# A change to a kernel

A Trainium2 kernel in raw Bass. Each change is traced through the code before it is run; then its result is given, and at the end why.

## The inputs

From the reference program:

~~~python
D_MODEL = 1024
BATCH = 1
SEQ = 256
DEPTH = 1
RET_HEADS = 8
RET_HEAD_DIM = 128
RET_WIDTH = RET_HEADS * RET_HEAD_DIM
RET_CHUNK = 128
ROPE_BASE = 10000.0
GN_EPS = 1e-5
POOL_WINDOWS = (2, 4, 8, 16)
POOL_GROUPS = len(POOL_WINDOWS)
POOL_WIDTH = D_MODEL
POOL_GROUP = POOL_WIDTH // POOL_GROUPS
N_BRANCHES = 2
IN_WIDTH = 4 * RET_WIDTH + POOL_WIDTH + N_BRANCHES * D_MODEL
N_EXPERTS = 32
TOP_K = 4
D_FF = D_MODEL
SWIGLU_ALPHA = 1.702
SWIGLU_LIMIT = 7.0
EXPERT_BLOCK = 128
PLE_DIM = 256
RMS_EPS = 1e-6
kernel_name = "hybrid_retention_pool_moe_block"
_drawn_inputs = setup_inputs
def setup_inputs(seed: int = 0) -> dict:
    key = jax.random.key(seed)
    ks = jax.random.split(key, 24)
    f32 = jnp.float32
    nrm = lambda k, shape, scale: jax.random.normal(k, shape, f32) * scale
    L = DEPTH
    return {
        "x": nrm(ks[0], (BATCH, SEQ, D_MODEL), 1.0),
        "p": nrm(ks[1], (DEPTH, BATCH, SEQ, PLE_DIM), 1.0),
        "positions": jnp.broadcast_to(jnp.arange(SEQ, dtype=jnp.int32)[None], (BATCH, SEQ)),
        "g_mix_norm": 1.0 + nrm(ks[2], (L, D_MODEL), 0.05),
        "w_in": nrm(ks[3], (L, D_MODEL, IN_WIDTH), D_MODEL ** -0.5),
        "g_ret_norm": 1.0 + nrm(ks[4], (L, RET_WIDTH), 0.05),
        "w_pool": nrm(ks[5], (L, POOL_GROUPS, POOL_GROUP, POOL_GROUP), POOL_GROUP ** -0.5),
        "pool_scale": 1.0 + nrm(ks[6], (L, POOL_WIDTH), 0.05),
        "w_branch": nrm(ks[7], (L, N_BRANCHES, RET_WIDTH, D_MODEL), RET_WIDTH ** -0.5),
        "w_out": nrm(ks[8], (L, D_MODEL, D_MODEL), D_MODEL ** -0.5),
        "g_ffn_norm": 1.0 + nrm(ks[9], (L, D_MODEL), 0.05),
        "w_router": nrm(ks[10], (L, D_MODEL, N_EXPERTS), D_MODEL ** -0.5),
        "b_router": nrm(ks[11], (L, N_EXPERTS), 0.01),
        "w_gate_up": nrm(ks[12], (L, N_EXPERTS, D_MODEL, 2 * D_FF), D_MODEL ** -0.5),
        "b_gate_up": nrm(ks[13], (L, N_EXPERTS, 2 * D_FF), 0.01),
        "w_down": nrm(ks[14], (L, N_EXPERTS, D_FF, D_MODEL), D_FF ** -0.5),
        "b_down": nrm(ks[15], (L, N_EXPERTS, D_MODEL), 0.01),
        "g_ple_norm": 1.0 + nrm(ks[16], (L, D_MODEL), 0.05),
        "w_ple_gate": nrm(ks[17], (L, D_MODEL, D_MODEL), D_MODEL ** -0.5),
        "w_ple_proj": nrm(ks[18], (L, PLE_DIM, D_MODEL), PLE_DIM ** -0.5),
        "g_final": 1.0 + nrm(ks[19], (D_MODEL,), 0.05),
    }
def setup_inputs(seed=0):
    import zlib
    import numpy as np
    out = dict(_drawn_inputs(seed))
    spreads = {}
    factors = {'b_gate_up': 8.0, 'b_down': 8.0, 'g_ple_norm': 7.371}
    for name, (base, spread) in spreads.items():
        noise = np.random.default_rng([zlib.crc32(name.encode()), seed]).standard_normal(out[name].shape)
        drawn = base * np.exp(spread * noise) if base else spread * noise
        out[name] = __import__('jax').numpy.asarray(drawn.astype(out[name].dtype))
    for name, factor in factors.items():
        out[name] = (out[name] * factor).astype(out[name].dtype)
    return out
~~~

## The kernel

This version passes the check below. Parts that the changes do not touch are left out, as marked.

~~~python
from contextlib import ExitStack
import concourse.bass as bass
from concourse import mybir
F32 = mybir.dt.float32
F32R = mybir.dt.float32r
I32 = mybir.dt.int32
ALU = mybir.AluOpType
ACT = mybir.ActivationFunctionType
AX = mybir.AxisListType
P = 128
SEQ, D = 256, 1024
TILES = SEQ // P
KD = D // P
HEADS = 8
N_EXPERTS, TOP_K = 32, 4
WINDOWS = (2, 4, 8, 16)
BLOCK = 64
BLOCKS_MAX = SEQ // BLOCK
RMS_EPS, GN_EPS = 1e-6, 1e-5
LIMIT, ALPHA = 7.0, 1.702
BIG = 3.0e38
TWO_PI_HI, TWO_PI_MID = 6.28125, 0.0019350051879882812
TWO_PI_LO = 6.283185307179586 - TWO_PI_HI - TWO_PI_MID
# ... lines 24 to 29 stand in the diff
POOL_CHUNK = 2 * POOL_AFTER
BRANCH, OUT = len(COLUMN_BLOCKS), len(COLUMN_BLOCKS) + 4
MIXER_BLOCKS = OUT + 2
MIXER_CHUNKS = 2 * MIXER_BLOCKS + 1
PARTS = 4
PIECE = 2 * N
PIECES = 6
PAIRS = N_EXPERTS // 2
UNITS = 2
UP_ROWS, DOWN_ROWS = 1, 2
UPS, DOWNS = 2 * KD // UNITS, KD // UNITS
PER_TURN = UPS + DOWNS
PLACES = SLOTS // UNITS
FINE = 2 * KD
# ... lines 44 to 47 left out
BIGS = (PAIRS - 1) * PER_TURN + DOWNS
ALL_USED = FINE + BIGS
ROUTE_TURN, BIAS_TURN, EMBED_TURN, DRAIN_TURN = 7, 8, 9, 12
PLE_BLOCK = MIXER_BLOCKS
PROJ_UNIT, P_UNIT = 18, 19
PLE_RAW = (4, 5, 16, 17)
LAST_DOWN = (0, 1, 2, 3, 12, 13, 14, 15)
# ... lines 55 to 102 left out
def ahead(block):
    return min(PARTS * (block + 1) + PIECES, PARTS * MIXER_BLOCKS)
# ... lines 105 to 115 left out
G_MIX, G_RET, G_POOL, G_FFN, G_PLE = (KD * i for i in range(5))
# ... lines 117 to 143 left out
def build(nc, t):
    ctx = ExitStack()
    with ctx:
        def sem(name):
            return ctx.enter_context(nc.semaphore(name))
        def sb(name, shape, over=None, before=0):
            views = []
            if over:
                with ExitStack() as freed:
                    if before:
                        freed.enter_context(nc.sbuf_tensor(name + "_before", [P, before], F32))
                    for n, part in over:
                        views.append(freed.enter_context(nc.sbuf_tensor(n, part, F32R)))
            return [ctx.enter_context(nc.sbuf_tensor(name, shape, F32))] + views
# ... lines 158 to 163 left out
        B = {i: sb(f"B{i}", [P, 2048])[0] for i in (0, 1)}
        for unit, which in enumerate(MIXER_BUFFERS, MIXER_SLOTS + PIECES):
            B[which] = ring[:, unit, :]
        hT = B["hT"].rearrange("p (k s) -> p k s", k=KD)
        const, = sb("const", [P, N_CONST])
        vecs, = sb("vecs", [P, VEC_COLUMNS])
        small, = sb("small", [P, 64])
        late, = sb("late", [P, 2 * D])
        bias_split = ctx.enter_context(nc.sbuf_tensor("bias_split", [P, 2 * D], F32R))
# ... lines 173 to 177 left out
        tail_parts = (over_0, over_1)
        ps = ctx.enter_context(nc.psum_tensor("ps", [P, 8, N], F32))
# ... lines 180 to 182 left out
        def rows(buf, width=D):
            return buf[:, 0:TILES * width].rearrange("p (t n) -> p t n", t=TILES)
        def cols(buf):
            return buf[:, :].rearrange("p (k s) -> p k s", k=KD)
        q, ret = rows(B[0]), rows(B[0])
        k = rows(B[1])
        scoresT = B[1][:, D:2 * D].rearrange("p (c n) -> p c n", c=TILES)
# ... lines 190 to 207 left out
        scratch = B[8][:, D:2 * D]
        hg = B[0][:, 0:D].rearrange("p (k s) -> p k s", k=KD)
        gate, up, slot_rows = B[0][:, D:2 * D], B[1][:, 0:D], B[1][:, 0:D]
# ... lines 211 to 213 left out
        actT = B[1][:, D:2 * D].rearrange("p (k s) -> p k s", k=KD)
# ... lines 215 to 232 left out
        w_router = piece(KD * N_EXPERTS).rearrange("p (k e) -> p k e", k=KD)
# ... lines 234 to 240 left out
        p_in = ring[:, P_UNIT, 0:TILES * SEQ].rearrange("p (t n) -> p t n", t=TILES)
        w_proj = ring[:, PROJ_UNIT, :].rearrange("p (c n) -> p c n", c=2)
        ple = rows(ring[:, PROJ_UNIT, :])
        b_down = late[0:N_EXPERTS, 0:D]
        g_final = late[:, D:2 * D]
        last_actT = ring[:, P_UNIT, 0:D]
        tail_scratch = ring[:, LAST_DOWN[4], 0:D]
        result = rows(B[0])
# ... lines 249 to 254 stand in the diff
        bias_loaded, bias_hi, bias_ready = map(sem, ("bias_loaded", "bias_hi", "bias_ready"))
        router_loaded, late_loaded = sem("router_loaded"), sem("late_loaded")
        p_loaded, proj_loaded, stored = map(sem, ("p_loaded", "proj_loaded", "stored"))
        vec_order = sem("vec_order")
        mixer_loaded = [sem(f"mixer_loaded{i}") for i in range(MIXER_SLOTS)]
        hi_ready, lo_ready = sem("hi_ready"), sem("lo_ready")
        first_hi, first_lo = sem("first_hi"), sem("first_lo")
        piece_used = sem("piece_used")
        hT_hi, ypT_hi, yrT_hi, mT_hi = map(sem, ("hT_hi", "ypT_hi", "yrT_hi", "mT_hi"))
        out_first_tile = sem("out_first_tile")
        pool_projected = sem("pool_projected")
        blank_ready = sem("blank_ready")
# ... lines 267 to 273 stand in the diff
        rotated, qkT_psum, qkT_ready, kz_ready = map(sem, ("rotated", "qkT_psum", "qkT_ready", "kz_ready"))
        ret_psum, scores_ready, kv_ready, ret_read = map(sem, ("ret_psum", "scores_ready", "kv_ready", "ret_read"))
        square_in, squared, sig_g = sem("square_in"), sem("squared"), sem("sig_g")
        pool_psum, mixT_ready, ypT_ready = map(sem, ("pool_psum", "mixT_ready", "ypT_ready"))
        yret_ready, yrT_psum, yrT_ready = map(sem, ("yret_ready", "yrT_psum", "yrT_ready"))
        branch_read, mT_psum, mT_ready, x_ready = map(sem, ("branch_read", "mT_psum", "mT_ready", "x_ready"))
        logits_psum, exp_in, exp_ready = map(sem, ("logits_psum", "exp_in", "exp_ready"))
        mask_ready, comb_ready, route_psum, route_ready = map(sem, ("mask_ready", "comb_ready", "route_psum", "route_ready"))
        bias_psum, bias_read, ple_read = map(sem, ("bias_psum", "bias_read", "ple_read"))
        pT_psum, pT_ready, ple_psum = sem("pT_psum"), sem("pT_ready"), sem("ple_psum")
        gate_sig, out_ready = sem("gate_sig"), sem("out_ready")
        first = ExpertSemaphores(sem, "first")
        more = ExpertSemaphores(sem, "more")
        more.pair_done, more.order = sem("more_pair_done"), sem("more_order")
        used = first.chunk_used
        loaded = [sem(f"loaded{i}") for i in range(PLACES)]
        fine_loaded = mixer_loaded + [sem(f"fine_loaded{i}") for i in range(MIXER_SLOTS, FINE)]
        held_actT = {DRAIN_TURN: ring[:, P_UNIT, D:2 * D], PAIRS - 1: last_actT}
        first_loaded = loaded[0:2]
        half_down = sem("half_down")
        last_rows = sem("last_rows")
        xT_or_gate_loaded = [sem(f"xT_or_gate_loaded{i}") for i in range(PARTS)]
        block = ctx.enter_context(nc.Block())
        def two_banks(b):
            return ps[:, b:b + 2, :].rearrange("p b n -> p (b n)")
        def bank_cols(b, n=KD):
# ... lines 300 to 311 left out
        def is_last_down(s, pair, down):
            return s is first and down and pair == PAIRS - 1
        def chunk_number(pair, q, down):
            turn = pair + 1 if down else pair
            if turn == PAIRS:
                return (PAIRS - 1) * PER_TURN + q
# ... lines 318 to 328 left out
        def up_weights(s, pair, h, c):
            if is_fine(s, pair):
                return fine_place(FINE_UNITS[2 * c + h])
            side = h if s is first else 0
            return place(place_of(s, pair, c, False))[:, side * SLOT:(side + 1) * SLOT]
        def down_weights(s, pair, h, c):
            row = 2 * (c % DOWN_ROWS) + (h if s is first else 0)
            return place(place_of(s, pair, c // DOWN_ROWS, True))[:, row * D:(row + 1) * D]
# ... lines 337 to 344 left out
        def piece_of(p):
            at = PLE_RAW[p // 2 - 2 * PLE_BLOCK] if p >= PARTS * PLE_BLOCK else chunk_of(p) % MIXER_SLOTS
            return ring[:, at, (p % 2) * PIECE:(p % 2 + 1) * PIECE]
        def split_of(p):
            return w_split[:, p % PIECES, :, :]
        def piece_loaded(eng, p):
            if p >= PARTS * PLE_BLOCK:
                eng.wait_ge(xT_or_gate_loaded[p // 2 - 2 * PLE_BLOCK], 32)
# ... lines 353 to 392 left out
        def more_pairs(name, eng, body, skipped, before=None):
# ... lines 394 to 410 left out
        def _(sp):
# ... lines 412 to 421 left out
            def load_first(start, end, signal):
                block = t["mixer"][0].rearrange("p n -> (p n)")[P * start:P * end].rearrange("(p n) -> p n", p=P)
                sp.dma_start(ring[:, 0, start:end], block).then_inc(signal, 16)
# ... lines 425 to 440 left out
            def load_half(pair, q, down):
                g = chunk_number(pair, q, down)
                if g >= len(LATE_PLACES):
                    sp.wait_ge(used, RING.free_at[g])
# ... lines 445 to 447 left out
            def load_two(pair, q, down):
                g = chunk_number(pair, q, down)
                sp.wait_ge(used, RING.free_at[g])
# ... lines 451 to 462 left out
            def load_embedding():
                sp.wait_ge(used, RING.retired[1])
# ... lines 465 to 470 left out
            def wait_for_piece(unit):
                piece = PARTS * MIXER_BLOCKS - 1 - (PARTS * MIXER_BLOCKS - 1 - (unit - MIXER_SLOTS)) % PIECES
                sp.wait_ge(piece_used, piece + 1)
# ... lines 474 to 477 left out
            sp.wait_ge(piece_used, PARTS * (BRANCH + 3))
# ... lines 479 to 501 left out
            def body(j, e, low):
                pair, side = (e >> 1).with_bounds(min_val=0, max_val=PAIRS - 1), (e & 1).with_bounds(min_val=0, max_val=1)
# ... lines 504 to 519 left out
            def load_last_down(c):
                g = chunk_number(PAIRS - 1, c // 2, True)
                sp.wait_ge(used, RING.free_at[g])
                at = RING.place[g]
                to = place(at)[:, c % 2 * 2 * D:(c % 2 + 1) * 2 * D].rearrange("p (h n) -> p h n", h=2)
                signal = late_load[c // 2][0] if c % 2 else loaded[at]
                sp.dma_start(to, t["down"][PAIRS - 1, c // 4, :, c % 4]).then_inc(signal, 16)
            for turn in range(2, PAIRS):
# ... lines 528 to 531 left out
                if turn == DRAIN_TURN:
                    sp.wait_ge(route_ready, 1)
                    more_pairs("sp", sp, body, skipped, before=(used, used_down(first, DRAIN_TURN - 1)))
            for c in range(KD):
                load_last_down(c)
            for at, unit in enumerate(PLE_RAW):
                sp.wait_ge(used, RING.raw_free[at])
                sp.dma_start(ring[:, unit, :], t["mixer"][MIXER_CHUNKS + at]).then_inc(xT_or_gate_loaded[at], 16)
            for i in range(TILES):
                sp.wait_ge(scaled, i + 1)
# ... lines 542 to 544 left out
        @block.tensor
        def _(pe):
            def mm(out, lhsT, rhs, start, stop):
                return pe.matmul(out, lhsT, rhs, start=start, stop=stop, skip_group_check=True)
# ... lines 549 to 555 left out
            def transpose16(src, done, free=None):
                for j in range(KD // 2):
# ... lines 558 to 561 left out
            def products(piece, part, i, parts, n_bank):
                hi, lo = parts
                split = split_of(piece)
                out, tokens = ps[:, n_bank + i, :], slice(i * P, (i + 1) * P)
                for kk in range(2):
                    c, columns = 2 * part + kk, slice(kk * N, (kk + 1) * N)
                    mm(out, hi[:, c, tokens], split[:, 0, columns], c == 0, False)
                    mm(out, hi[:, c, tokens], split[:, 1, columns], False, False)
                    last = mm(out, lo[:, c, tokens], split[:, 0, columns], False, c == KD - 1)
                return last
            def project(block, parts, n_bank, ready=None, which=range(PARTS)):
                for part in which:
                    if ready:
                        pe.wait_ge(*ready(part))
                    pe.wait_ge(lo_ready, PARTS * block + part + 1)
                    products(PARTS * block + part, part, 0, parts, n_bank)
                    products(PARTS * block + part, part, 1, parts, n_bank).then_inc(piece_used, 1)
            def first_products():
                hi, lo = hT_parts
                split = split_of(0)
                for c in range(2):
                    columns = slice(c * N, (c + 1) * N)
                    tokens = [slice(i * P, (i + 1) * P) for i in range(TILES)]
# ... lines 585 to 589 left out
                    for i in range(TILES):
                        mm(ps[:, i, :], hi[:, c, tokens[i]], split[:, 0, columns], c == 0, False)
# ... lines 592 to 595 left out
                    for i in range(TILES):
                        mm(ps[:, i, :], hi[:, c, tokens[i]], split[:, 1, columns], False, False)
                    pe.wait_ge(hT_ready, c + 1)
                    for i in range(TILES):
                        last = mm(ps[:, i, :], lo[:, c, tokens[i]], split[:, 0, columns], False, False)
                last.then_inc(piece_used, 1)
            def project_by_tile(block, parts, n_bank, first_done):
                for part in range(PARTS):
# ... lines 604 to 611 stand in the diff
                    mm(ps[:, n, :], sel[0:2 * N_EXPERTS, :], bias_all[:, n * N:(n + 1) * N], True, False)
            pe.wait_ge(blank_ready, 1)
            for _ in range(WARM_UP):
                mm(ps[:, 6, 0:P], blank, blank, True, True)
            def column_block(j):
                if j >= 2:
                    pe.wait_ge(*block_read(j - 2))
                if j == 0:
                    first_products()
                    project(j, hT_parts, 0, lambda part: (hT_ready, 2 * part + 2), range(1, PARTS))
                else:
                    project(j, hT_parts, 2 * (j % 2))
            def scores(g):
# ... lines 625 to 630 left out
                for c in range(TILES):
                    for i in range(4):
                        h = 4 * g + i
                        last = mm(ps[:, 4 + c, i * P:(i + 1) * P], kT[:, h, c * P:(c + 1) * P],
# ... lines 635 to 638 left out
                for i in range(4):
                    h = 4 * g + i
                    last = mm(ps[:, 6, i * P:(i + 1) * P], k[:, 0, h * P:(h + 1) * P],
                              v[:, 0, h * P:(h + 1) * P], True, True)
                last.then_inc(ret_psum, 1)
            def inner(g):
                pe.wait_ge(scores_ready, 2 * g + 2)
                for c in range(TILES):
                    for i in range(4):
                        h = 4 * g + i
                        last = mm(ps[:, 4 + c, i * P:(i + 1) * P], scoresT[:, c, i * P:(i + 1) * P],
# ... lines 650 to 652 left out
                for i in range(4):
                    h = 4 * g + i
                    last = mm(ps[:, 7, i * P:(i + 1) * P], qT[:, h, P:2 * P], kv[:, i * P:(i + 1) * P], True, True)
                last.then_inc(ret_psum, 1)
            def pool_mix():
                pe.wait_ge(ret_read, 2)
                for j in range(4):
                    for kk in range(2):
# ... lines 661 to 664 left out
                        mm(out[:, 0:P], uc[0], const[:, m:m + P], True, True)
                        mm(out[:, P:2 * P], uc[0], const[:, m + P:m + 2 * P], True, False)
                        last = mm(out[:, P:2 * P], uc[1], const[:, m + 2 * P:m + 3 * P], False, True)
                    last.then_inc(pool_psum, 1)
            def pool_project():
# ... lines 670 to 672 left out
                for m in range(KD):
                    for kk in range(2):
                        last = mm(ps[:, 4 + m // 2, (m % 2) * SEQ:(m % 2 + 1) * SEQ],
# ... lines 676 to 709 left out
            for unit in range(4):
# ... lines 711 to 714 left out
                if unit == 0:
                    pe.wait_ge(ypT_ready, KD)
# ... lines 717 to 720 left out
            def finish_by_tile(half, n):
# ... lines 722 to 728 left out
                pe.wait_ge(x_ready, TILES)
                for j in range(2):
                    transpose_bank(x, 4 + j, j, xT_psum)
                for part, piece in pieces:
                    products(piece, part, 1, mergedT_parts, 2 * n).then_inc(piece_used, 1)
            for turn in range(4):
# ... lines 735 to 738 left out
                for which in range(2):
# ... lines 740 to 743 left out
                    products(piece, part, 1, mergedT_parts, 2 * n).then_inc(piece_used, 1)
# ... lines 745 to 756 left out
            for i in range(TILES):
                pe.wait_ge(x_ready, TILES + i + 1)
# ... lines 759 to 765 left out
            for c in range(4, KD):
                if c % 2 == 0:
                    pe.wait_ge(hT_ready, KD + c // 2 - 1)
# ... lines 769 to 780 left out
            mm(ps[:, 4, N_EXPERTS:2 * N_EXPERTS], ones, mask[:, 0, :], False, True).then_inc(route_psum, 1)
# ... lines 782 to 828 left out
            def scatter(s, pair):
                pe.wait_ge(s.st_ready, pair + 1)
                pe.wait_ge(s.os_ready, pair + 1)
                for i in range(4):
                    n, tile = i // 2, i % 2
                    mm(ps[:, SUM_BANKS[i], :], scatterT[:, tile * P:(tile + 1) * P],
                       slot_rows[:, n * N:(n + 1) * N], True, True).then_inc(s.scattered, 1)
# ... lines 836 to 870 left out
            def pair_turn(turn, is_first=False):
# ... lines 872 to 885 left out
                if turn == PAIRS - 1:
# ... lines 887 to 894 left out
                lhsT = held_actT[turn - 1].rearrange("p (k s) -> p k s", k=KD) if drained else actT
                down(first, turn - 1, 4, lhsT)
            def late_down(pair, lhsT, chunks, bank):
                for c in chunks:
                    for h in range(2):
                        down_ready(pe, first, pair, h, c)
                    both(first, pair, down_weights, lhsT, c, D, bank, c % DOWN_ROWS == DOWN_ROWS - 1)
# ... lines 902 to 922 left out
            for turn in range(2, PAIRS):
# ... lines 924 to 938 left out
            pe.wait_ge(first.actT_ready, 2 * (PAIRS - 1))
            late_down(PAIRS - 2, actT, range(4), 4)
            act_to_width(first, PAIRS - 1, 6)
            scatter_weights(first, PAIRS - 2)
            late_down(PAIRS - 2, actT, range(4, KD), 4)
            pe.wait_ge(first.actT_ready, 2 * PAIRS)
            scatter(first, PAIRS - 2)
            last_lhsT = last_actT.rearrange("p (k s) -> p k s", k=KD)
            late_down(PAIRS - 1, last_lhsT, range(4), 0)
            scatter_weights(first, PAIRS - 1)
            late_down(PAIRS - 1, last_lhsT, range(4, 6), 0)
            for c in (6, 7):
                down_ready(pe, first, PAIRS - 1, 0, c)
            for n in range(2):
                for c in (6, 7):
                    for h in range(2):
                        last = mm(ps[h * BLOCK:(h + 1) * BLOCK, n, :], last_lhsT[:, c, h * BLOCK:(h + 1) * BLOCK],
                                  down_weights(first, PAIRS - 1, h, c)[:, n * N:(n + 1) * N], False, c == KD - 1)
                        if n and h and c == KD - 1:
                            last.then_inc(used, 1)
                if n == 0:
# ... lines 960 to 966 stand in the diff
                else:
                    pe.wait_ge(first.os_ready, PAIRS)
                mm(ps[:, SUM_BANKS[i], :], scatterT[:, tile * P:(tile + 1) * P],
                   slot_rows[:, n * N:(n + 1) * N], True, True).then_inc(first.scattered, 1)
            def turn_half(n):
# ... lines 972 to 982 stand in the diff
            def step(ins):
                own[0] += 1
                ins.then_inc(mean_square, 1)
                pool.wait_ge(mean_square, own[0])
            def root(dst, src, n, eps):
                step(nc.gpsimd.tensor_scalar(dst, src, 1.0 / n, eps, ALU.mult, ALU.add))
                nc.gpsimd.tensor_tensor(dst, dst, exponent[:, 0:dst.shape[1]], ALU.pow).then_inc(rstd_ready, 1)
            step(nc.gpsimd.memset(exponent, -0.5))
            pool.wait_ge(ss_ready, TILES)
            root(rstd, ss, D, RMS_EPS)
            pool.wait_ge(var_ready, 1)
            root(var, var, P, GN_EPS)
            pool.wait_ge(ss_ready, TILES * 3)
            step(nc.gpsimd.tensor_tensor(ss, ss_half[:, 0, :], ss_half[:, 1, :], ALU.add))
            root(rstd, ss, D, RMS_EPS)
            pool.wait_ge(ss_ready, TILES * 4)
            root(rstd, ss, D, RMS_EPS)
            pool.wait_ge(half_squares, TILES)
            step(nc.gpsimd.tensor_scalar(ss, ss_half[:, 0, :], RMS_EPS, None, ALU.add))
# ... lines 1002 to 1007 stand in the diff
            e = act_eng
            e.dma_start(vecs[:, :], t["vectors"]).then_inc(vec_loaded, 16)
            e.dma_start(xT[:, 0:2, :], t["xT"][0]).then_inc(xT_or_gate_loaded[0], 16)
            e.dma_start(const[:, 0:EARLY], t["const"][:, 0:EARLY]).then_inc(early_loaded, 16)
            e.wait_ge(mean_square, 1)
            nc.scalar.activation(small[:, 14:15], exponent[:, 0:1], ACT.Copy)
            split = [0]
            def split_hi(end):
                for p in range(split[0], end):
                    if p % 2 == 0:
                        piece_loaded(e, p)
                    if p >= PIECES:
                        e.wait_ge(piece_used, p - PIECES + 1)
                    nc.scalar.copy(split_of(p)[:, 0, :], piece_of(p)).then_inc(hi_ready, 1)
                split[0] = max(end, split[0])
            def high(parts, psum, n, g, done, bank=4, blocks=range(KD)):
                for c in blocks:
                    if c % 2 == 0:
                        e.wait_ge(psum, n + c // 2 + 1)
                    nc.scalar.activation(parts[0][:, c, :], ps[:, bank + c // 2, (c % 2) * SEQ:(c % 2 + 1) * SEQ], ACT.Copy,
                                         scale=vecs[:, g + c:g + c + 1]).then_inc(done, 1)
            def high_x(c):
                nc.scalar.activation(hT_parts[0][:, c, :], xT[:, c, :], ACT.Copy,
                                     scale=vecs[:, G_MIX + c:G_MIX + c + 1]).then_inc(hT_hi, 1)
# ... lines 1032 to 1035 left out
            nc.scalar.copy(split_of(0)[:, 0, 0:N], piece_of(0)[:, 0:N]).then_inc(first_hi, 1)
            high_x(1)
            e.wait_ge(first_loaded[1], 16)
            nc.scalar.copy(split_of(0)[:, 0, N:], piece_of(0)[:, N:]).then_inc(hi_ready, 1)
            split[0] = 1
            for part in range(1, PARTS):
# ... lines 1042 to 1046 left out
                split_hi(part + 1)
            split_hi(ahead(-1))
            for i in range(TILES):
# ... lines 1050 to 1052 left out
                nc.scalar.activation(scratch, x[:, i, :], ACT.Square, accum_out=ss[:, i:i + 1]).then_inc(ss_ready, 1)
# ... lines 1054 to 1056 left out
            def copies_qk(n):
                for j in range(4):
                    e.wait_ge(qkT_psum, 4 * n + j + 1)
                    nc.scalar.copy((qT, kT)[n][:, 2 * j:2 * j + 2, :], bank_cols(4 + j, 2)).then_inc(qkT_ready, 1)
            def read_block(j, dst, func):
                n = j % 2
                split_hi(ahead(j))
                e.wait_ge(piece_used, PARTS * (j + 1))
                for i in range(TILES):
                    nc.scalar.activation(dst[:, i, n * N:(n + 1) * N], ps[:, 2 * n + i, :], func,
                                         scale=rstd[:, i:i + 1]).then_inc(read_act, 1)
            def read_kv(g):
                e.wait_ge(ret_psum, 5 * g + 3)
                nc.scalar.copy(kv, ps[:, 6, :]).then_inc(kv_ready, 1)
            for j in range(4):
                split_hi(ahead(j))
# ... lines 1073 to 1080 left out
            nc.scalar.copy(bias_all, bias_raw).then_inc(bias_hi, 1)
# ... lines 1082 to 1088 left out
            def silu_block(j):
                n = j % 2
                split_hi(ahead(j))
                e.wait_ge(piece_used, PARTS * (j + 1))
                for i in range(TILES):
                    nc.scalar.activation(silu_g[:, i, n * N:(n + 1) * N], ps[:, 2 * n + i, :], ACT.Sigmoid,
                                         scale=rstd[:, i:i + 1]).then_inc(sig_g, 1)
# ... lines 1096 to 1102 left out
            nc.scalar.activation(square, ret, ACT.Square).then_inc(squared, 1)
            read_block(10, gates[0], ACT.Sigmoid)
            for j in range(4):
                e.wait_ge(pool_psum, j + 1)
                nc.scalar.copy(mixedT[:, 2 * j:2 * j + 2, :], bank_cols(4 + j, 2)).then_inc(mixT_ready, 1)
            e.dma_start(w_router, t["w_router"][0].rearrange("(k p) n -> p k n", p=P)).then_inc(router_loaded, 16)
            e.dma_start(b_router, t["b_router"].to_broadcast([P, N_EXPERTS])).then_inc(router_loaded, 16)
            read_block(11, gates[0], ACT.Sigmoid)
            high(ypoolT_parts, pool_projected, 0, G_POOL, ypT_hi)
            read_block(12, gates[1], ACT.Sigmoid)
            read_block(13, gates[1], ACT.Sigmoid)
            high(yretT_parts, yrT_psum, 0, G_RET, yrT_hi)
            for j in range(4):
                split_hi(ahead(BRANCH + 2) if j < 2 else ahead(OUT))
                e.wait_ge(mT_psum, j + 1)
                nc.scalar.copy(mergedT_parts[0][:, 2 * j:2 * j + 2, :], bank_cols(4 + j, 2)).then_inc(mT_hi, 1)
            for c in range(4):
                if c % 2 == 0:
                    e.wait_ge(xT_psum, c // 2 + 1)
                nc.scalar.activation(hT[:, c, :], ps[:, 4 + c // 2, (c % 2) * SEQ:(c % 2 + 1) * SEQ], ACT.Copy,
                                     scale=vecs[:, G_FFN + c:G_FFN + c + 1]).then_inc(hT_first, 1)
            for n in range(2):
                for i in range(TILES):
                    e.wait_ge(x_ready, TILES * n + i + 1)
                    if n:
                        e.wait_ge(ss_ready, TILES + i + 1)
                    nc.scalar.activation(gate[:, i * N:(i + 1) * N], x[:, i, n * N:(n + 1) * N], ACT.Square,
                                         accum_out=ss_half[:, n, i:i + 1]).then_inc(ss_ready, 1)
            e.wait_ge(rstd_ready, 3)
            for i in range(TILES):
                nc.scalar.activation(xn[:, i, :], x[:, i, :], ACT.Copy, scale=rstd[:, i:i + 1]).then_inc(xn_ready, 1)
# ... lines 1134 to 1137 left out
            def sigmoid(s, pair):
                e.wait_ge(s.gate_ready, pair + 1)
                nc.scalar.activation(gate, gate, ACT.Sigmoid, scale=ALPHA).then_inc(s.sig_ready, 1)
            def read_actT(s, pair, bank=4):
                for half in range(2):
                    e.wait_ge(s.act_xposed, 2 * pair + half + 1)
                    nc.scalar.copy(B[1][:, D + half * N:D + (half + 1) * N], ps[:, bank + half, :]).then_inc(s.actT_ready, 1)
            def read_down(s, pair, bank=4):
                e.wait_ge(s.chunk_used, used_down(s, pair))
                nc.scalar.copy(slot_rows, two_banks(bank)).then_inc(s.os_ready, 1)
            def hold_actT(pair, bank):
                for half in range(2):
                    e.wait_ge(first.act_xposed, 2 * pair + half + 1)
                    nc.scalar.copy(held_actT[pair][:, half * N:(half + 1) * N], ps[:, bank + half, :]).then_inc(first.actT_ready, 1)
            def pair_turn(turn):
# ... lines 1153 to 1156 left out
                if turn == PAIRS - 1:
# ... lines 1158 to 1169 left out
            for turn in range(1, PAIRS):
# ... lines 1171 to 1173 left out
                    more_pairs("act", e, body, skipped)
                if turn == 1:
                    e.wait_ge(used, FINE)
                    e.dma_start(b_down, t["b_down"][0]).then_inc(late_loaded, 16)
                    e.dma_start(g_final, t["g_final"].unsqueeze(0).to_broadcast([P, D])).then_inc(late_loaded, 16)
                if turn == EMBED_TURN:
                    e.wait_ge(pT_psum, 1)
                    nc.scalar.copy(pT, bank_cols(3, 2)).then_inc(pT_ready, 1)
# ... lines 1182 to 1187 stand in the diff
                split_hi(PARTS * PLE_BLOCK + part + 3)
            for i in range(TILES):
                if i:
                    e.wait_ge(ss_ready, 3 * TILES + i)
                nc.scalar.activation(tail_scratch, x[:, i, :], ACT.Square, accum_out=ss[:, i:i + 1]).then_inc(ss_ready, 1)
            split_hi(PARTS * PLE_BLOCK + 2 * PARTS)
# ... lines 1194 to 1200 stand in the diff
                                     scale=rstd[:, i:i + 1]).then_inc(gate_sig, 1)
            def square_half(n, i):
                e.wait_ge(x_ready, 2 * TILES + 4 + 2 * n + i + 1)
                if n or i:
                    e.wait_ge(half_squares, 2 * n + i)
                nc.scalar.activation(tail_scratch[:, 0:N], x[:, i, n * N:(n + 1) * N], ACT.Square, scale=D ** -0.5,
                                     accum_out=ss_half[:, n, i:i + 1]).then_inc(half_squares, 1)
            def scale_first(i):
                e.wait_ge(scaled_gain, i + 1)
                e.wait_ge(rstd_ready, 5 + i)
                nc.scalar.activation(result[:, i, 0:N], result[:, i, 0:N], ACT.Copy, scale=rstd[:, i:i + 1]).then_inc(scaled, 1)
            gate_half(0, 0)
# ... lines 1213 to 1222 stand in the diff
            counts_of = {}
            order = [vec_order]
            def step(ins, s=None):
                s = s or order[0]
                c = counts_of.setdefault(id(s), Count())
                ins.then_inc(s, 1)
                c.n += 1
                dve.wait_ge(s, c.value())
# ... lines 1231 to 1236 left out
            split = [0]
            def split_lo(end):
                for p in range(split[0], end):
                    dve.wait_ge(hi_ready, p + 1)
                    hi, lo = split_of(p)[:, 0, :], split_of(p)[:, 1, :]
                    post(ve.tensor_tensor(lo, piece_of(p), hi.bitcast(F32), ALU.subtract), lo_ready)
                split[0] = max(end, split[0])
            def low(parts, g, high, n, done, bank=4, blocks=range(KD)):
                for c in blocks:
                    if c % 2 == 0:
                        dve.wait_ge(high, n + c + 2)
                    post(ve.scalar_tensor_tensor(parts[1][:, c, :], ps[:, bank + c // 2, (c % 2) * SEQ:(c % 2 + 1) * SEQ],
                                                 vecs[:, g + c:g + c + 1], parts[0][:, c, :].bitcast(F32),
                                                 ALU.mult, ALU.subtract), done)
            def low_x(c):
                dve.wait_ge(hT_hi, c + 1)
                post(ve.scalar_tensor_tensor(hT_parts[1][:, c, :], xT[:, c, :], vecs[:, G_MIX + c:G_MIX + c + 1],
                                             hT_parts[0][:, c, :].bitcast(F32), ALU.mult, ALU.subtract), hT_ready)
            def rotary_angles():
                step(ve.tensor_copy(pos, pos_int))
                dve.wait_ge(early_loaded, 16)
                step(ve.tensor_tensor(cos, const[:, INVF:INVF + 64].unsqueeze(1).to_broadcast([P, TILES, 64]), across(pos, 64), ALU.mult))
                step(ve.tensor_scalar(nsin, cos, 1.0 / 6.283185307179586, ROUND, ALU.mult, ALU.add))
                step(ve.tensor_scalar(nsin, nsin, ROUND, None, ALU.subtract))
                step(ve.scalar_tensor_tensor(angle, nsin, -TWO_PI_HI, cos, ALU.mult, ALU.add))
                step(ve.scalar_tensor_tensor(angle, nsin, -TWO_PI_MID, angle, ALU.mult, ALU.add))
                step(ve.scalar_tensor_tensor(angle, nsin, -TWO_PI_LO, angle, ALU.mult, ALU.add))
                step(ve.tensor_scalar(angle, angle, 3.1415925, -3.1415925, ALU.min, ALU.max))
                step(ve.scalar_tensor_tensor(turns, angle, -1.0, angle, ALU.mult, ALU.min))
                step(ve.tensor_scalar(turns, turns, 1.5707963267948966, None, ALU.add), angles_ready)
            def rotary_tables():
                dve.wait_ge(sin_ready, 2)
                dve.wait_ge(rstd_ready, 1)
                step(ve.tensor_tensor(both_tables, both_tables,
                                      rstd.unsqueeze(1).unsqueeze(3).to_broadcast([P, 2, TILES, 64]), ALU.mult))
                step(ve.tensor_scalar(nsin, sin, -1.0, None, ALU.mult))
            for c, after, done in ((0, first_hi, first_lo), (1, hi_ready, lo_ready)):
                columns = slice(c * N, (c + 1) * N)
                low_x(c)
                dve.wait_ge(after, 1)
                post(ve.tensor_tensor(split_of(0)[:, 1, columns], piece_of(0)[:, columns],
                                      split_of(0)[:, 0, columns].bitcast(F32), ALU.subtract), done)
            split[0] = 1
            for part in range(1, PARTS):
# ... lines 1281 to 1290 left out
            for j in range(4):
# ... lines 1292 to 1295 left out
                dve.wait_ge(piece_used, PARTS * (j + 1))
                for i in range(TILES):
                    src = heads4(ps[:, 2 * n + i, :])
                    step(ve.tensor_tensor(rot_a.rearrange("p (h f) -> p h f", f=64),
                                          ps[:, 2 * n + i, :].rearrange("p (h f) -> p h f", f=64),
                                          per_head(cos[:, i, :], 8), ALU.mult))
                    step(ve.tensor_tensor(heads4(rot_b)[:, :, 0, :], src[:, :, 1, :], per_head(nsin[:, i, :], 4), ALU.mult))
                    step(ve.tensor_tensor(heads4(rot_b)[:, :, 1, :], src[:, :, 0, :], per_head(sin[:, i, :], 4), ALU.mult), read_dve)
# ... lines 1304 to 1361 left out
            for unit in range(4):
                n, is_a = unit // 2, unit % 2
                split_lo(ahead(BRANCH + unit))
                dve.wait_ge(piece_used, PARTS * (BRANCH + unit + 1))
# ... lines 1366 to 1381 left out
            for n in range(2):
                for i in range(TILES):
                    if n and i == 0:
                        dve.wait_ge(out_first_tile, 1)
                    else:
                        dve.wait_ge(piece_used, PARTS * OUT + 6 + 2 * n)
# ... lines 1388 to 1461 left out
            def finish_activation(s, pair):
                dve.wait_ge(s.sig_ready, pair + 1)
                for half in range(2):
                    columns = slice(half * N, (half + 1) * N)
# ... lines 1466 to 1472 left out
            def accumulate(s, pair, which=range(4)):
                for i in which:
                    dve.wait_ge(s.scattered, 4 * pair + i + 1)
                    n, tile = i // 2, i % 2
                    z = x[:, tile, n * N:(n + 1) * N]
                    step(ve.tensor_tensor(z, z, ps[:, SUM_BANKS[i], :], ALU.add), s.acc_done)
# ... lines 1479 to 1482 left out
            def pair_turn(turn, is_first=False):
                prepares = turn not in (DRAIN_TURN, PAIRS - 1)
                if not is_first and turn != DRAIN_TURN + 1:
                    read_weights(first, turn - 2)
                    accumulate(first, turn - 2)
# ... lines 1488 to 1496 left out
            def read_ple():
                for i in range(4):
# ... lines 1499 to 1501 left out
                    step(ve.tensor_copy(ple[:, tile, n * N:(n + 1) * N], ps[:, i, :]), ple_read)
            def add_output_bias():
                for i in range(4):
# ... lines 1505 to 1507 left out
                    step(ve.tensor_tensor(z, z, ps[:, i, :], ALU.add), bias_read)
# ... lines 1509 to 1523 left out
            def body(j, e, low):
# ... lines 1525 to 1533 left out
                accumulate(more, j)
# ... lines 1535 to 1541 left out
            for turn in range(2, PAIRS):
# ... lines 1543 to 1548 left out
                    read_ple()
                if turn == DRAIN_TURN:
                    read_weights(first, turn - 1)
                    accumulate(first, turn - 1)
                    order[0] = more.order
                    more_pairs("dve", dve, body, skipped)
                    order[0] = vec_order
                    prepare(turn + 1)
            read_weights(first, PAIRS - 2)
# ... lines 1558 to 1568 stand in the diff
            own(x_ready).n += 4
            split_lo(PARTS * PLE_BLOCK + 2)
            for part in range(1, PARTS):
# ... lines 1572 to 1592 stand in the diff
    r = np.arange(P)
    c[:, IDENT:IDENT + P] = np.eye(P)
    c[:, INVF:INVF + 64] = np.power(np.float32(10000.0), -(np.arange(64, dtype=np.float32) / np.float32(64)))
    c[:, TRI:TRI + P] = r[:, None] < r[None, :]
    c[:, ONES:ONES + P] = 1.0
    c[:, IOTA:EYE] = np.arange(1, EYE - IOTA + 1)
    scale = float(P) ** -0.5
    log_gamma = np.log1p(-np.exp2(-5.0 - np.arange(HEADS)))
    for h in range(HEADS):
        d = r[None, :] - r[:, None]
        c[:, DMAT + h * P:DMAT + (h + 1) * P] = np.where(d >= 0, np.exp(log_gamma[h] * np.maximum(d, 0)) * scale, 0)
        c[:, ZETA + h] = np.exp(log_gamma[h] * (P - 1 - r)) * scale
# ... lines 1605 to 1614 left out
def vectors(inputs):
# ... lines 1616 to 1619 left out
    for i, name in enumerate(("g_mix_norm", "g_ret_norm", "pool_scale", "g_ffn_norm", "g_ple_norm")):
        words[:, KD * i:KD * (i + 1)] = words_of(name).reshape(KD, P).T
    words[:, POSITIONS:] = np.asarray(inputs["positions"][0], np.int32).reshape(TILES, P).T
    return words.view(np.float32)
def chunks(inputs):
    import numpy as np
    def halves(w, columns):
        block = w.reshape(2, KD // 2, P, -1)[:, :, :, columns]
        return [half.transpose(1, 0, 2).reshape(P, SLOT) for half in block]
    w_in, w_branch, w_out, w_gate = (np.asarray(inputs[n][0]) for n in ("w_in", "w_branch", "w_out", "w_ple_gate"))
    made = []
    for j, cb in enumerate(COLUMN_BLOCKS):
        if j == POOL_AFTER:
            made.append(np.asarray(inputs["w_pool"][0]).reshape(KD, P, SEQ).transpose(1, 0, 2).reshape(P, SLOT))
        made += halves(w_in, slice(cb * N, (cb + 1) * N))
    width = [slice(n * N, (n + 1) * N) for n in range(2)]
# ... lines 1636 to 1642 left out
    first = made[0]
# ... lines 1644 to 1646 left out
def by_pairs(w, rows):
    import numpy as np
    w = np.asarray(w).reshape(PAIRS, 2, KD // rows, rows, P, -1)
    return np.ascontiguousarray(w.transpose(0, 2, 4, 3, 1, 5))
def kernel(**inputs):
# ... lines 1652 to 1657 left out
    arrays["in_xT"] = np.ascontiguousarray(inputs["x"][0].T.reshape(PARTS, 2, P, SEQ).transpose(0, 2, 1, 3))
# ... lines 1659 to 1661 left out
    tensors["y"] = nc.dram_tensor("out_y", (1, SEQ, D), F32, kind="ExternalOutput").ap()
    build(nc, tensors)
    return run_bass_kernel_spmd(nc, [arrays], core_ids=[0]).results[0]["out_y"]
~~~

## The check

Each version is built for the chip and then run in the instruction-level simulator with its race detector on. The run must end, and the outputs must be finite and agree with the reference within bounds. A version can fail by a data race, a semaphore race, a deadlock, NaN or inf, wrong values, a read of memory that it has not written, or a refusal by the build. The simulator fills memory that was never written with NaN and refuses most reads of bytes that still belong to an earlier tile. The race detector takes semaphore waits and drains, with what follows from them, as order. Queue order serves between TensorE's matmuls and transposes, except in the row-tile case below; on another engine it does not order a compute instruction's write after an earlier compute instruction's read, whatever the distance. It also counts as data races, when nothing orders them, two engines on one PSUM bank and 32-partition quadrant, reads included; two matmuls from different row tiles of one tiling mode into one bank and quadrant; and two Pool instructions in which different Q7 cores both read or both write the same 16 partitions, the cores being counted from each operand's start partition. A wait on an engine's compute instruction covers its earlier compute instructions. Most reads of SBUF or PSUM bytes last written under another tensor's name are refused, padding included.

## Change 1, to the kernel above

~~~diff
--- before.py
+++ after.py
@@ -24,6 +24,8 @@
 ROUND = 12582912.0
 SLOTS, SLOT = 20, 2048
 N = 512
+QUARTER = N // 2
+SIDE_BANKS = (7, 0)
 COLUMN_BLOCKS = [0, 1, 2, 3, 4, 5, 8, 9, 6, 7, 10, 11, 12, 13]
 POOL_AFTER = 12
 MIXER_SLOTS = 6
@@ -249,6 +251,7 @@
         ple_gate = B[1][:, :].rearrange("p (h t n) -> p h t n", h=2, t=TILES)
         pos, ss, rstd, neg, tot = (small[:, 2 * i:2 * i + 2] for i in range(5))
         ss_half = small[:, 10:10 + 2 * TILES].rearrange("p (n t) -> p n t", n=2)
+        ss_side = small[:, 15:16]
         mean, var, exponent = (small[:, i:i + 16] for i in (16, 32, 48))
         x_loaded = [sem(f"x_loaded{i}") for i in range(TILES)]
         vec_loaded, early_loaded, const_loaded = map(sem, ("vec_loaded", "early_loaded", "const_loaded"))
@@ -267,7 +270,7 @@
         angles_ready, sin_ready = sem("angles_ready"), sem("sin_ready")
         ss_ready, xn_ready, xT_psum, hT_ready = map(sem, ("ss_ready", "xn_ready", "xT_psum", "hT_ready"))
         hT_first, logitT_psum, logitT_ready = map(sem, ("hT_first", "logitT_psum", "logitT_ready"))
-        gate_first_tile, half_squares, scaled = map(sem, ("gate_first_tile", "half_squares", "scaled"))
+        gate_part, half_squares, scaled = map(sem, ("gate_part", "half_squares", "scaled"))
         scaled_gain = sem("scaled_gain")
         var_ready, mean_square, rstd_ready = sem("var_ready"), sem("mean_square"), sem("rstd_ready")
         read_dve, read_act = sem("read_dve"), sem("read_act")
@@ -604,8 +607,17 @@
                     pe.wait_ge(lo_ready, PARTS * block + part + 1)
                     last = products(PARTS * block + part, part, 0, parts, n_bank)
                 last.then_inc(first_done, 1)
-                for part in range(PARTS):
-                    products(PARTS * block + part, part, 1, parts, n_bank).then_inc(piece_used, 1)
+                hi, lo = parts
+                tokens = slice(P, 2 * P)
+                for side in range(2):
+                    out = ps[:, SIDE_BANKS[side], 0:QUARTER]
+                    for c in range(KD):
+                        split = split_of(PARTS * block + c // 2)
+                        columns = slice((c % 2) * N + side * QUARTER, (c % 2) * N + (side + 1) * QUARTER)
+                        mm(out, hi[:, c, tokens], split[:, 0, columns], c == 0, False)
+                        mm(out, hi[:, c, tokens], split[:, 1, columns], False, False)
+                        last = mm(out, lo[:, c, tokens], split[:, 0, columns], False, c == KD - 1)
+                    last.then_inc(first_done, 1)
             def up_bias(s, pair, banks=range(4)):
                 pe.wait_ge(s.sel_ready, pair + 1)
                 for n in banks:
@@ -960,7 +972,7 @@
                     last.then_inc(half_down, 1)
             pe.wait_ge(first.acc_done, 4 * (PAIRS - 1))
             pe.wait_ge(first.st_ready, PAIRS)
-            for i in range(4):
+            def scatter_last(i):
                 n, tile = i // 2, i % 2
                 if n:
                     pe.wait_ge(last_rows, 1)
@@ -972,11 +984,14 @@
                 pe.wait_ge(first.acc_done, 4 * (PAIRS - 1) + 2 * n + 2)
                 for j in (2 * n, 2 * n + 1):
                     transpose_bank(x, j, j, xT_psum)
+            for i in range(3):
+                scatter_last(i)
             turn_half(0)
+            scatter_last(3)
             project(PLE_BLOCK, tail_parts, 4, lambda part: (hT_ready, KD + 2 + 2 * part + 2), range(1))
             turn_half(1)
             project(PLE_BLOCK, tail_parts, 4, lambda part: (hT_ready, KD + 2 + 2 * part + 2), range(1, PARTS))
-            project_by_tile(PLE_BLOCK + 1, tail_parts, 6, gate_first_tile)
+            project_by_tile(PLE_BLOCK + 1, tail_parts, 6, gate_part)
         @block.gpsimd
         def _(pool):
             own = [0]
@@ -1002,6 +1017,9 @@
             for i in range(TILES):
                 pool.wait_ge(half_squares, TILES + i + 1)
                 step(nc.gpsimd.tensor_tensor(ss[:, i:i + 1], ss[:, i:i + 1], ss_half[:, 1, i:i + 1], ALU.add))
+                if i:
+                    pool.wait_ge(half_squares, 2 * TILES + 1)
+                    step(nc.gpsimd.tensor_tensor(ss[:, i:i + 1], ss[:, i:i + 1], ss_side, ALU.add))
                 nc.gpsimd.tensor_tensor(rstd[:, i:i + 1], ss[:, i:i + 1], exponent[:, 0:1], ALU.pow).then_inc(rstd_ready, 1)
         @block.scalar
         def _(act_eng):
@@ -1182,6 +1200,9 @@
             e.wait_ge(half_down, 1)
             nc.scalar.copy(slot_rows[:, 0:N], ps[:, 0, :]).then_inc(first.os_ready, 1)
             e.wait_ge(used, ALL_USED - DOWNS)
+            split_hi(PARTS * PLE_BLOCK + 1)
+            e.wait_ge(used, ALL_USED)
+            nc.scalar.copy(slot_rows[:, N:], ps[:, 1, :]).then_inc(last_rows, 1)
             split_hi(PARTS * PLE_BLOCK + 2)
             for part in range(PARTS):
                 high(tail_parts, xT_psum, 4, G_PLE, hT_hi, 0, (2 * part, 2 * part + 1))
@@ -1194,7 +1215,7 @@
             e.wait_ge(rstd_ready, 4)
             def gate_half(n, i):
                 if n and i == 0:
-                    e.wait_ge(gate_first_tile, 1)
+                    e.wait_ge(gate_part, 1)
                 else:
                     e.wait_ge(piece_used, PARTS * (PLE_BLOCK + n + 1))
                 nc.scalar.activation(ple_gate[:, n, i, :], ps[:, 4 + 2 * n + i, :], ACT.Sigmoid,
@@ -1213,10 +1234,24 @@
             gate_half(0, 1)
             square_half(0, 0)
             square_half(0, 1)
-            for i in range(TILES):
-                gate_half(1, i)
-                square_half(1, i)
-                scale_first(i)
+            def gate_side(side):
+                columns = slice(side * QUARTER, (side + 1) * QUARTER)
+                e.wait_ge(gate_part, 2 + side)
+                nc.scalar.activation(ple_gate[:, 1, 1, columns], ps[:, SIDE_BANKS[side], 0:QUARTER], ACT.Sigmoid,
+                                     scale=rstd[:, 1:2]).then_inc(gate_sig, 1)
+            def square_side(side):
+                e.wait_ge(x_ready, 2 * TILES + 4 + 4 + side)
+                e.wait_ge(half_squares, 3 + side)
+                nc.scalar.activation(tail_scratch[:, 0:QUARTER], x[:, 1, N + side * QUARTER:N + (side + 1) * QUARTER], ACT.Square,
+                                     scale=D ** -0.5, accum_out=(ss_half[:, 1, 1:2], ss_side)[side]).then_inc(half_squares, 1)
+            gate_half(1, 0)
+            square_half(1, 0)
+            gate_side(0)
+            scale_first(0)
+            square_side(0)
+            gate_side(1)
+            square_side(1)
+            scale_first(1)
         @block.vector
         def _(dve):
             ve = nc.vector
@@ -1558,11 +1593,8 @@
             make_weighted(first, (N_EXPERTS - 2, N_EXPERTS - 1))
             accumulate(first, PAIRS - 2)
             read_weights(first, PAIRS - 1)
-            dve.wait_ge(used, ALL_USED)
-            step(ve.tensor_copy(slot_rows[:, N:], ps[:, 1, :]), last_rows)
-            accumulate(first, PAIRS - 1, (0, 1))
             split_lo(PARTS * PLE_BLOCK + 1)
-            accumulate(first, PAIRS - 1, (2,))
+            accumulate(first, PAIRS - 1, (0, 1, 2))
             low(tail_parts, G_PLE, hT_hi, KD, hT_ready, 0, (0, 1))
             accumulate(first, PAIRS - 1, (3,))
             dve.sem_inc(x_ready, 4)
@@ -1572,21 +1604,25 @@
                 low(tail_parts, G_PLE, hT_hi, KD, hT_ready, 0, (2 * part, 2 * part + 1))
                 split_lo(PARTS * PLE_BLOCK + part + 2)
             split_lo(PARTS * PLE_BLOCK + 2 * PARTS)
-            def add_embedding(n, i):
-                dve.wait_ge(gate_sig, 2 * n + i + 1)
-                z = x[:, i, n * N:(n + 1) * N]
-                g = ple_gate[:, n, i, :]
-                step(ve.tensor_tensor(g, g, ple[:, i, n * N:(n + 1) * N], ALU.mult))
+            def add_embedding(n, i, start=0, end=N):
+                dve.wait_ge(gate_sig, 2 * n + i + 1 + start // QUARTER)
+                z = x[:, i, n * N + start:n * N + end]
+                g = ple_gate[:, n, i, start:end]
+                step(ve.tensor_tensor(g, g, ple[:, i, n * N + start:n * N + end], ALU.mult))
                 step(ve.tensor_tensor(z, z, g, ALU.add), x_ready)
             for i in range(TILES):
                 add_embedding(0, i)
             for i in range(TILES):
                 post(ve.tensor_tensor(result[:, i, 0:N], x[:, i, 0:N], g_final[:, 0:N], ALU.mult), scaled_gain)
-            for i in range(TILES):
-                add_embedding(1, i)
+            def scale_second(i):
                 dve.wait_ge(rstd_ready, 5 + i)
                 post(ve.scalar_tensor_tensor(result[:, i, N:2 * N], x[:, i, N:2 * N], rstd[:, i:i + 1], g_final[:, N:2 * N],
                                              ALU.mult, ALU.mult), out_ready)
+            add_embedding(1, 0)
+            add_embedding(1, 1, 0, QUARTER)
+            scale_second(0)
+            add_embedding(1, 1, QUARTER, N)
+            scale_second(1)
 def constants():
     import numpy as np
     c = np.zeros((P, N_CONST), np.float32)
~~~

### Trace

**Step 1. The diff, hunk by hunk.**
- Constants: `QUARTER = 256`, `SIDE_BANKS = (7, 0)`.
- `ss_side = small[:, 15:16]` is a new per-partition word.
- Semaphore `gate_first_tile` becomes `gate_part`.
- `project_by_tile`: tile 1 goes as two 256-column sides into banks 7 and 0. Each side increments `first_done`; `piece_used` is no longer incremented there.
- PE tail: `scatter_last(3)` moves behind `turn_half(0)`.
- Pool: a third addend for tile 1, behind `half_squares` 5.
- ACT: it takes over the bank 1 to `slot_rows[:, N:]` copy, between two `split_hi` calls.
- ACT tail: `gate_side`, `square_side`, new order.
- DVE: the copy and its `used` wait go, and `split_lo` comes earlier.
- DVE tail: `add_embedding` gets a column range, and `scale_second` is interleaved.

**Step 2. The constants and `small`.** `pos, ss, rstd, neg, tot` take columns 0 to 9, `ss_half` takes 10 to 13, the early ACT activation writes 14, and `mean` starts at 16. Column 15 is free in the printed lines. ACT's `square_side(1)` writes it through `accum_out`, and Pool reads it after `half_squares` 5, so it is never read unwritten.

**Step 3. The two sides on PE.** The banks get `first_done` 1 for tile 0 in bank 6, 2 for bank 7 and 3 for bank 0. In each side, `c == 0` starts the group and clears that bank only; the other 23 matmuls add, ending at `c == 7`. The Trainium skill states that a starting matmul clears has-written bits over the whole 2 KiB bank ("PSUM — Partial Sum Buffer"). The two sides lie in separate banks, so neither erases the other. Column slices for c = 0, side 0 are 0:256; c = 7, side 1 gives 768:1024 of piece 3. These match the layout in `products`.

Are all four split pieces still present? They have been waited for in the tile 0 loop, they take four different places modulo `PIECES`, and nothing splits a later piece.

**Step 4. Does anybody still use bank 0 or 7?** Bank 0 last held the transposes of `turn_half(0)`. ACT's `high` reads it, then DVE's `low`, which waits for `hT_hi` and increments `hT_ready`. PE waits for `hT_ready` in `project(PLE_BLOCK, ...)` up to `KD + 2 + 8`, which covers both readers. Bank 7 was already tile 1's bank; any accumulate read there comes before the DVE's later `lo_ready` increments that PE waits for. Each `accumulate` is a `step` that waits for its own end. Both banks are free.

**Step 5. The lost `piece_used` increments.** The last split is p = 4·`PLE_BLOCK` + 7. Its wait is p − 6 + 1 = 4·`PLE_BLOCK` + 2, which the first gate block reaches. `gate_half(0, i)` waits for 4·(`PLE_BLOCK` + 1), also reached. `gate_half(1, 1)` is no longer called. The output projection's second half has its own `finish_by_tile`; part of its body is left out. No printed wait lacks its increment.

**Step 6. The copy moved to ACT.** ACT waits for `used` at `ALL_USED`, which PE's last matmul into bank 1 (n = 1, h = 1, c = 7) increments. So bank 1 is complete. Could PE's `scatter(first, PAIRS - 2)` still read `slot_rows[:, N:]`? It was issued earlier on PE, and the wait on the later matmul covers it.

PE's `scatter_last(2)` waits for `last_rows`, and `turn_half(0)`, which writes bank 1, follows it in PE order. Thus bank 1 is not overwritten under ACT's read. Later `ple_gate` writes to the same B[1] bytes wait for `piece_used`, which is behind the scatters.

**Step 7. Can ACT stall before that copy?** `split_hi(PARTS * PLE_BLOCK + 1)` needs the first raw gate load and an old `piece_used`. SP issues that load after `used` counts that PE makes in its last downs. Those downs wait for weights and for `actT_ready` already given by ACT; `half_down` makes PE wait for nothing. Piece + 1 is the second half of the same load. No cycle forms.

**Step 8. DVE without `wait_ge(used, ALL_USED)`.** Which accesses relied on it? `split_lo` for piece 80 (`MIXER_BLOCKS` is 20) now may run during the last downs. It waits for `hi_ready` 81, and ACT gave that after `used` at `ALL_USED - DOWNS`, so all ups are finished. The raw data is in unit 4, not in `LAST_DOWN`. The place of `w_split` stands in left-out lines, but ACT already wrote the high half of the same piece at this point before the change. If it lies in the ring behind `MIXER_SLOTS`, as the unit numbering indicates, piece 80 (80 % 6 = 2) is unit 8, outside `LAST_DOWN` (0–3, 12–15) too. `accumulate` keeps its own `scattered` waits.

**Step 9. `scatter_last(3)` behind `turn_half(0)`.** The transposes read x columns 0:512 after `acc_done` 4·15 + 2, given by accumulates 0 and 1. Accumulates 2 and 3 write columns 512:1024 only. DVE runs 0, 1, 2, then `low` of blocks 0 and 1, then 3. `low` needs `high`, which needs `turn_half(0)`, which needs accumulates 0 and 1: no cycle. `turn_half(1)` waits for `acc_done` 64, after scatter 3 on PE and accumulate 3.

Can the scatter's bank be 0 or 1? `SUM_BANKS` is not printed. Before the change the transposes into 0 and 1 waited only for accumulates 0 and 1, so a third or fourth sum there would already have been overwritten.

A new overlap exists: ACT and DVE may write blocks 0 and 1 of `tail_parts` while PE reads `scatterT` and `slot_rows` for scatter 3. `slot_rows` is in B[1]. The places of `over_0`, `over_1` and `scatterT` are left out, so this stays a small open risk.

**Step 10. Tail counts.** `gate_sig` reaches 1, 2, 3, 4, 5; `add_embedding` waits for 1, 2, 3, then 4 (start 0) and 2+1+1+1 = 5 (start 256). `x_ready` stands at 8 before the embedding and reaches 9 to 13. The squares wait for 9, 10, 11, then 12 and 13. `half_squares` reaches 1 to 5: Pool waits for 2, 3, 4, 5, and ACT's sides wait for 3 and 4, so rewrites of `tail_scratch` are ordered.

**Step 11. Is `rstd[:, 1:2]` replaced too early?** Both `gate_side` calls read the old value. Pool writes the new one after `half_squares` 5, from `square_side(1)`, which ACT issues after `gate_side(1)`; the wait covers the earlier read. For tile 0, Pool writes after count 3, behind `gate_half(1, 0)`. Pool's three updates of `ss` are each a `step` with a wait.

**Step 12. Tail deadlock.** ACT's `scale_first(0)` needs `rstd_ready` 5, which needs only `half_squares` 3. `square_side(0)` needs `x_ready` 12, and DVE gives that before `scale_second(0)`. `gate_side(1)` needs only PE. DVE's second side then gives 13, ACT gives `half_squares` 5, Pool gives `rstd_ready` 6, and both scalings run. Eps is added once per tile, and the two quarter sums replace one half sum.

**Step 13. Weighing.** No fault follows from the printed lines. The riskiest new access is PE's write of bank 0 after its transposes, closed by the `hT_ready` waits in `project`. Next is the new `rstd[:, 1:2]` timing, closed by `pool.wait_ge(half_squares, 2 * TILES + 1)`. The unprinted overlays behind step 9 leave some chance of a data race. The forecast is a pass.

Verdict before the run: it passes the check (chance of passing: 82 in 100).

### Result

The version passed the check. It also gave the right result on a Trainium2 chip.

## Why change 1 passed

A near version failed with a data race:

~~~text
PsumBankConflict: PSUM bank conflict (core 0): Activation READ(ps) and the earlier PE WRITE(ps) both use PSUM bank 7, partitions 0-31, and nothing orders them: the earlier instruction is PE instruction #3397 and engine Activation is only synchronized with PE instructions through #3378.
Prior Instruction I-5097 :  PE Matmult out=[dt.float32@ps_set+3840:[[4096, 128], [1, 256]]] in=[dt.float32r@w_split_set+6400:[[12288, 128], [1, 256]], dt.float32r@over_0_set+1664:[[2048, 128], [1, 128]]] start_tensor_calc=False stop_tensor_calc=False tile_size=(128, 128) tile_position=(0, 0) 
[cut]
~~~

From that version to this one:

~~~diff
--- before.py
+++ after.py
@@ -26,4 +26,5 @@
 N = 512
 QUARTER = N // 2
+SIDE_BANKS = (7, 0)
 COLUMN_BLOCKS = [0, 1, 2, 3, 4, 5, 8, 9, 6, 7, 10, 11, 12, 13]
 POOL_AFTER = 12
@@ -610,5 +611,5 @@
                 tokens = slice(P, 2 * P)
                 for side in range(2):
-                    out = ps[:, n_bank + 1, side * QUARTER:(side + 1) * QUARTER]
+                    out = ps[:, SIDE_BANKS[side], 0:QUARTER]
                     for c in range(KD):
                         split = split_of(PARTS * block + c // 2)
@@ -1237,5 +1238,5 @@
                 columns = slice(side * QUARTER, (side + 1) * QUARTER)
                 e.wait_ge(gate_part, 2 + side)
-                nc.scalar.activation(ple_gate[:, 1, 1, columns], ps[:, 7, columns], ACT.Sigmoid,
+                nc.scalar.activation(ple_gate[:, 1, 1, columns], ps[:, SIDE_BANKS[side], 0:QUARTER], ACT.Sigmoid,
                                      scale=rstd[:, 1:2]).then_inc(gate_sig, 1)
             def square_side(side):
~~~

The easiest place to break is the overlap this change creates: ACT's `gate_side(0)` starts once `gate_part` reaches 2, while PE is still issuing the 24 matmuls of side 1. `out = ps[:, SIDE_BANKS[side], 0:QUARTER]` with `SIDE_BANKS = (7, 0)` puts PE in bank 0 while ACT reads bank 7.

The near version kept both sides in bank `n_bank + 1`, which is 7. Its message shows this. `ps_set+3840` is 7·512 + 256, the second quarter. `w_split_set+6400` is 3·2048 + 256 and `over_0_set+1664` is 6·256 + 128, so c = 6, side 1. ACT was synchronized only through #3378; #3397 is 19 later, the first matmul of c = 6 after 18 for c = 0 to 5. The bytes were disjoint, yet the bank was shared. The deciding rule is the Trainium skill's "PSUM — Partial Sum Buffer": two engines may not access one bank and quadrant at once, even at disjoint columns. The message applies it.

Bank 0 is free by then. Its transposes are read by `high` and `low`, and PE passes `hT_ready` in `project(PLE_BLOCK, ...)` first. `gate_side(1)` waits for `gate_part` 3, so all of side 1 is done.

The trace in hindsight. The forecast was right. Steps 3 and 4 decided it: they place the sides in banks 7 and 0 and show bank 0 drained through `hT_ready`. They stop short of the main hazard, though: separate banks are justified only by the has-written clear, and ACT's read of one side during PE's writes of the other is never tested. Step 8's place for `w_split` and step 9's `SUM_BANKS` and overlays rested on left-out lines. The pass settles for this kernel that the checker finds no race in the overlap left open in step 9, and the chip result was right.

To carry over. When a PSUM result is split so that another engine reads the first part while TensorE still writes the second, check that the parts lie in different banks (or quadrants), and that the extra bank's earlier readers are waited for.
